# A change to a kernel

A Trainium2 kernel in raw Bass. Each change is traced through the code before it is run; then its result is given, and at the end why.

## The inputs

From the reference program:

~~~python
D_MODEL = 1024
BATCH = 1
SEQ = 512
DEPTH = 1
DEC_BATCH = 8
DEC_SEQ = 4
PAST_LEN = 256
PAGE_SIZE = 128
N_META = 16
EPS = 1e-6
D_FF = 2816
NH_M = 4
DH_M = D_MODEL // NH_M
D_M = NH_M * DH_M
CONV_W = 4
CHUNK_M = 64
NH_D = 8
DH_D = D_MODEL // (2 * NH_D)
DK_D = 2 * DH_D
DV_D = 2 * DH_D
D_D = NH_D * DV_D
ROT_DIM = DH_D // 4
ROPE_THETA = 500000.0
Q_BLOCK = 128
IN_WIDTHS = (D_M, D_M, NH_M, NH_M, NH_D * DK_D, NH_D * DK_D, D_D, D_MODEL, D_MODEL)
N_IN = sum(IN_WIDTHS)
kernel_name = "mlstm_diffattn_gated_hybrid_step"
~~~

The reference program's inputs, by name, type and shape:

~~~text
x_prompt: float32 [1, 512, 1024]
x_sample: float32 [8, 4, 1024]
cache_k: float32 [1, 20, 128, 8, 128]
cache_v: float32 [1, 20, 128, 8, 128]
page_table: int32 [8, 2]
state_C: float32 [1, 8, 4, 256, 256]
state_n: float32 [1, 8, 4, 256]
state_m: float32 [1, 8, 4]
state_conv: float32 [1, 8, 3, 1024]
meta_tokens: float32 [16, 1024]
ffn1_norm: float32 [1, 1024]
ffn1_w_gate: float32 [1, 1024, 2816]
ffn1_w_up: float32 [1, 1024, 2816]
ffn1_w_down: float32 [1, 2816, 1024]
mix_norm: float32 [1, 1024]
w_in: float32 [1, 1024, 7176]
conv_w: float32 [1, 4, 1024]
conv_b: float32 [1, 1024]
w_mq: float32 [1, 4, 256, 256]
w_mk: float32 [1, 4, 256, 256]
w_mv: float32 [1, 4, 256, 256]
b_igate: float32 [1, 4]
b_fgate: float32 [1, 4]
mlstm_norm: float32 [1, 4, 256]
lambda_q1: float32 [1, 64]
lambda_k1: float32 [1, 64]
lambda_q2: float32 [1, 64]
lambda_k2: float32 [1, 64]
subln: float32 [1, 128]
w_proj_a: float32 [1, 1024, 1024]
w_proj_b: float32 [1, 1024, 1024]
w_out: float32 [1, 1024, 1024]
ffn2_norm: float32 [1, 1024]
ffn2_w_gate: float32 [1, 1024, 2816]
ffn2_w_up: float32 [1, 1024, 2816]
ffn2_w_down: float32 [1, 2816, 1024]
final_norm: float32 [1024]
~~~

## The kernel

This version passes the check below. Parts that the changes do not touch are left out, as marked.

~~~python
from contextlib import ExitStack
import numpy as np
import concourse.bass as bass
from concourse import mybir
D = 1024
SEQ, NMETA, NB, DSEQ = 512, 16, 8, 4
PAST, PAGE = 256, 128
DFF = 2816
HM, DHM = 4, 256
HD, DHD = 8, 64
ROT, THETA = 16, 500000.0
EPS = 1e-6
LAMBDA_INIT = 0.2
NP_ = SEQ + NMETA
NS = NB * DSEQ
T = NP_ + NS
H2 = T // 2
DT = D // 128
# ... lines 19 to 26 left out
BLOCKS = [(0, 128), (128, 128), (256, 128), (384, 128), (512, 16), (NP_, NS)]
WOFF = [0, 528, 928, 1200, 1344, 1360]
EXT = 3 + NP_ + NB * 7
# ... lines 30 to 81 left out
def build(nc, ins, outs, const_ap):
# ... lines 83 to 89 left out
    with ctx:
        cursor = [16512]
        def at(name, shape, dt, offset=None):
            size = int(np.prod(shape[1:])) * 4
            if offset is None:
                offset = cursor[0]
                cursor[0] += (size + 31) // 32 * 32
            return nc.alloc_sbuf_tensor_at(name, shape, dt, offset=offset)
# ... lines 98 to 100 left out
        slots = cursor[0]
# ... lines 102 to 112 left out
        R = cursor[0]
        mlw = at("mlw", [128, 3, 2 * HM, DHM], f32, slots)
        kpage = at("kpage", [128, 2, 2, D], f32, slots)
        vpage = at("vpage", [128, 2, D], f32, slots + 16384)
        kout = at("kout", [128, 2, D], f32, slots)
        h_hi = at("h_hi", [128, FT, T], f32r, R)
        h_lo = at("h_lo", [128, FT, T], f32r, R + FT * T * 4)
        xtok = at("xtok", [112, 5, D], f32, R)
        vecs = at("vecs", [G_N, 128], f32, R + 5 * D * 4)
        lrow = at("lrow", [1, 4, DHD], f32, R + 5 * D * 4 + 512)
        lprod = at("lprod", [1, 4 * DHD], f32, R + 5 * D * 4 + 512 + 1024)
        TB4 = DT * T * 4
        RQ = R + EXT * DT * 4 + TB4
        E = at("E", [128, DT, EXT], f32, R)
        cc = at("cc", [128, DT, T], f32, R + EXT * DT * 4)
        qm = at("qm", [128, DT, T], f32, RQ)
        km = at("km", [128, DT, T], f32, RQ + TB4)
        RV = RQ + 2 * TB4
        vtok = at("vtok", [128, 6, D], f32, RV)
        RW = RV + 6 * D * 4
        rows = at("rows", [HM, 5, T], f32, RW)
        ktok = at("ktok", [128, 6, D], f32, R)
        P6 = at("P6", [128, 1392], f32, R + 6 * D * 4)
        tC = at("tC", [128, 2, T], f32, R + 6 * D * 4 + 5568)
        small2 = at("small2", [128, 512], f32, RW + 5 * T * 4)
# ... lines 138 to 141 left out
        gw_lo = at("gw_lo", [128, DT, 36], f32r, RQ + 2304)
        sconv = at("sconv", [24, D], f32, RQ + 4096)
        cvt = at("cvt", [128, DT, 27], f32, slots + 24576)
        cvo = at("cvo", [27, D], f32, slots + 24576 + 1024)
# ... lines 146 to 152 stand in the diff
        npo = at("npo", [1, D], f32, slots + 27648)
        assert slots + 27648 + 4096 <= slots_end
        hm_hi = at("hm_hi", [128, DT, T], f32r, R)
        hm_lo = at("hm_lo", [128, DT, T], f32r, R + TB4)
# ... lines 157 to 159 left out
        Pat = [at(f"Pat{i}", [128, 2, NP_], f32, R + 2 * TB4 + 2 * NP_ * 4 * i if i < 2 else slots + 24576)
# ... lines 161 to 163 left out
        Qbd = at("Qbd", [128, NB, HD, 64], f32, R + 2 * TB4)
# ... lines 165 to 169 left out
        KT = [[at(f"KT{b}{i}", [128, 4, PAST + NS], f32, o) for i, o in enumerate(where)] for b, where in
              enumerate(((slots + 24576, slots + 24576 + KT4), (R - 256 - 3 * T * 4, RW + 3328)))]
        assert slots + 24576 + 2 * KT4 <= slots_end and KT4 <= 3 * T * 4 and 3328 + KT4 <= 5 * T * 4
# ... lines 173 to 178 left out
        ps = ctx.enter_context(nc.psum_tensor("ps", [128, 8, 512], f32))
# ... lines 180 to 194 left out
        dec8 = small2[0:NB, 208:212]
        nT = small2[:, 244:308].rearrange("p (k s) -> p k s", k=2)
        qs = at("qs", [128, DT, NS], f32, slots + 31744)
# ... lines 198 to 201 left out
        def sem(name):
            return ctx.enter_context(nc.semaphore(name))
# ... lines 204 to 208 left out
        ring_full, ring_act, ring_dve = sem("ring_full"), sem("ring_act"), sem("ring_dve")
        evac = [sem(f"evac{s}") for s in range(2)]
        tile_hi, tile_lo, om_prod = sem("tile_hi"), sem("tile_lo"), sem("om_prod")
        act_step, dve_step = sem("act_step"), sem("dve_step")
# ... lines 213 to 258 left out
        def product(pe, p, j, s, bank, x_hi, x_lo, k0=0, first=True, last=True):
            pe.wait_ge(lo_done[s], j + (p.before + 1))
            for half in range(2):
                cols = slice(half * H2, (half + 1) * H2)
                for k in range(p.nk):
                    for a, (w, x) in enumerate(((w_hi, x_hi), (w_hi, x_lo), (w_lo, x_hi))):
                        mm = pe.matmul(ps[:, bank + half, 0:H2], w[s][:, k, :], x[:, k0 + k, cols],
# ... lines 266 to 268 left out
        def two(bank):
            return ps[:, bank:bank + 2, 0:H2]
        def tok(t):
            return t.rearrange("p (b n) -> p b n", b=2)
# ... lines 273 to 279 left out
        STAGES = ["load", "norm1", "up1", "down1", "norm2", "xm", "project", "states", "heads", "om",
                  "a_qkv", "rotary", "attend", "sample", "subln", "b", "out", "norm3", "up2", "down2", "last"]
        def begin(eng, name):
            for s in (pe_stage, act_stage, dve_stage):
                eng.wait_ge(s, STAGES.index(name))
        def end(eng, s):
# ... lines 286 to 293 stand in the diff
            "subln": ["a"] * HD,
            "last": ["a", "d", "a", "d", "a"],
        }
        jobs, first_job = [], {}
        for key, who in RING.items():
            first_job[key] = len(jobs)
            jobs += who
        def ring_bank(n):
            return 2 * (n % 4)
        def score_job(b):
# ... lines 304 to 309 stand in the diff
            if n >= 4:
                ring_done(pe, n - 4)
        def ring_wait(eng, n):
            eng.wait_ge(ring_full, n + 1)
            return ring_bank(n)
        def wide(bank, rows_, cols):
            return ps[0:rows_, bank:bank + 2, :].rearrange("p b n -> p (b n)")[:, 0:cols]
        in_x, in_small = sem("in_x"), sem("in_small")
        in_g, in_mlw, in_page, in_sc = sem("in_g"), sem("in_mlw"), sem("in_page"), sem("in_sc")
        in_state = [sem(f"in_state{i}") for i in range(4)]
        in_k = [sem(f"in_k{i}") for i in range(2)]
        in_v, in_n, in_trig = sem("in_v"), sem("in_n"), sem("in_trig")
        stored = sem("stored")
        st_state = [sem(f"st_state{i}") for i in range(4)]
        st_k = [sem(f"st_k{i}") for i in range(2)]
        st_c = sem("st_c")
        ones_ready, lam_row, lam_exp, lam_neg = sem("ones_ready"), sem("lam_row"), sem("lam_exp"), sem("lam_neg")
        sq_ready, sq_used, rstd_ready = sem("sq_ready"), sem("sq_used"), sem("rstd_ready")
        xt_ready, xhi_ready, xlo_done = sem("xt_ready"), sem("xhi_ready"), sem("xlo_done")
        gw_zero, ghi, glo, gates_full, gates_read = (sem("gw_zero"), sem("ghi"), sem("glo"), sem("gates_full"),
                                                     sem("gates_read"))
        xs_ready, cvt_ready, conv_ready, c_ready = sem("xs_ready"), sem("cvt_ready"), sem("conv_ready"), sem("c_ready")
        row_arg, row_fun, m_ready = sem("row_arg"), sem("row_fun"), sem("m_ready")
        qs_ready, kwb_ready = sem("qs_ready"), sem("kwb_ready")
        ct_full, ct_ready, cu_full, c_new, iq_full = sem("ct_full"), sem("ct_ready"), sem("cu_full"), sem("c_new"), sem("iq_full")
# ... lines 335 to 347 left out
        pairs = [(h, b) for h in range(HM) for b in range(NB)]
        block = ctx.enter_context(nc.Block())
        @block.sync
        def _(sp):
            xp = ins["x_prompt"][0]
            sp.dma_start(con[:, :], const_ap[:, 0:C_N]).then_inc(in_c, 16)
            sp.dma_start(xtok[0:16, 0, :], ins["meta_tokens"]).then_inc(in_x, 16)
# ... lines 355 to 358 left out
            sp.dma_start(xtok[80:112, 4, :], ins["x_sample"].rearrange("b t d -> (b t) d")).then_inc(in_x, 16)
# ... lines 360 to 363 left out
            sp.dma_start(vecs[G_CW:G_CW + 32, :],
                         ins["conv_w"][0].rearrange("j (i p) -> (j i) p", p=128)).then_inc(in_small, 16)
            sp.dma_start(vecs[G_ML:G_ML + 8, :],
                         ins["mlstm_norm"][0].rearrange("h (i p) -> (h i) p", p=128)).then_inc(in_small, 16)
            sp.dma_start(vecs[G_SUB:G_SUB + 1, :], ins["subln"]).then_inc(in_small, 16)
            for i, name in enumerate(("lambda_q1", "lambda_k1", "lambda_q2", "lambda_k2")):
                sp.dma_start(lrow[0:1, i, :], ins[name]).then_inc(in_small, 16)
            with nc.allow_non_contiguous_dma(reason="a few words"):
                sp.dma_start(bgate[:, 0:1], ins["b_igate"].rearrange("a h -> h a")).then_inc(in_small, 16)
                sp.dma_start(bgate[:, 1:2], ins["b_fgate"].rearrange("a h -> h a")).then_inc(in_small, 16)
                sp.dma_start(m0row, ins["state_m"][0].rearrange("b h -> h b")).then_inc(in_small, 16)
# ... lines 375 to 392 left out
            sp.dma_start(sconv[:, :], ins["state_conv"][0].rearrange("b j d -> (b j) d")).then_inc(in_sc, 16)
            sp.dma_start(page_sb[0:1, :], ins["page_table"].rearrange("b g -> (b g)").unsqueeze(0)).then_inc(in_page, 16)
            begin(sp, "project")
            for i, name in enumerate(("w_mv", "w_mq", "w_mk")):
                sp.dma_start(mlw[:, i, :, :], ins[name][0].rearrange("h (k p) n -> p (h k) n", p=128)).then_inc(in_mlw, 16)
# ... lines 398 to 406 left out
            sp.dma_start(nst[:, :, :], ins["state_n"][0]).then_inc(in_n, 16)
            sp.dma_start(nrow[:, :], ins["state_n"][0].rearrange("b h d -> (b h) d")).then_inc(in_n, 16)
# ... lines 409 to 427 left out
            for i in range(4):
                sp.wait_ge(st_state[i], 16 * len(pairs) // 4)
# ... lines 430 to 435 left out
            sp.dma_start(trig[:, :, :], const_ap[:, C_COS:C_ALL].rearrange("p (c t) -> p c t", c=2)).then_inc(in_trig, 16)
            stream(p_qkv)
            for part in range(2):
                for i, (t0, n) in enumerate(BLOCKS):
                    ring_done(sp, first_job["rotary"] + 16 + 6 * part + i)
                    if part == 0:
                        dst = v_prompt[0, 0, t0:t0 + n] if i < 5 else v_sample[0].rearrange("b t h d -> (b t) h d")
                        sp.dma_start(dst.rearrange("t h d -> t (h d)"), vtok[0:n, i, :]).then_inc(stored, 16)
# ... lines 444 to 450 left out
            def page(b, g):
                return bass.ds(sp.value_load(page_sb[0:1, 2 * b + g:2 * b + g + 1], min_val=0, max_val=N_POOL - 1), 1)
            def load_k(b):
                if b >= 2:
                    sp.wait_ge(ring_full, score_job(b - 2) + 4)
                for g in range(2):
# ... lines 457 to 466 stand in the diff
            load_v(0)
            load_k(2)
            for b in range(1, NB):
                if b + 2 < NB:
                    load_k(b + 2)
# ... lines 472 to 477 left out
            for t in range(5):
# ... lines 479 to 481 left out
                elif t < 4:
# ... lines 483 to 488 left out
        def _(pe):
            def transpose(out, in_, k):
                return pe.transpose(out, in_, con[0:k, C_ID:C_ID + k])
            def transpose8(n, in_of, nt, k=128):
                for i in range(DT):
                    mm = transpose(ps[0:nt, ring_bank(n) + i // 4, 128 * (i % 4):128 * (i % 4) + 128], in_of(i), k)
                mm.then_inc(ring_full, 1)
# ... lines 496 to 527 left out
            for i in range(DT):
# ... lines 529 to 532 left out
                mm.then_inc(ring_full, 1)
# ... lines 534 to 538 left out
            pe.matmul(ps[:, ring_bank(DT) + 1, 0:1], ones[0:1, :], lam2[:, 2:3], start=True, stop=True).then_inc(ring_full, 1)
# ... lines 540 to 570 left out
            mm.then_inc(ring_full, 1)
            n += 1
            pe.wait_ge(in_mlw, 48)
            for blk, (t0, nt) in enumerate(BLOCKS):
# ... lines 575 to 583 left out
                mm.then_inc(ring_full, 1)
# ... lines 585 to 591 left out
            for blk, (t0, nt) in enumerate(BLOCKS):
                for w, r in enumerate((1, 0)):
                    transpose(ps[0:nt, ring_bank(n), 8 * blk + 4 * w:8 * blk + 4 * w + 4], rows[:, r, t0:t0 + nt], HM)
            transpose(ps[0:NB, ring_bank(n), 64:68], wlast, HM)
# ... lines 596 to 598 left out
            mm.then_inc(ring_full, 1)
            n += 1
            for i in range(DT):
                h, m = i // 2, i % 2
                pe.wait_ge(c_ready, 2 * h + 2)
                for w in range(2):
                    ring_free(pe, n)
                    for half in range(2):
                        for k in range(2):
                            mm = pe.matmul(ps[:, ring_bank(n) + half, 0:H2],
                                           mlw[:, 1 + w, 2 * h + k, 128 * m:128 * m + 128],
                                           cc[:, 2 * h + k, half * H2:(half + 1) * H2], start=k == 0, stop=k == 1)
                    mm.then_inc(ring_full, 1)
                    n += 1
            ring_done(pe, n - 1)
            for blk, (t0, nt) in enumerate(BLOCKS):
                ring_free(pe, n)
                transpose8(n, lambda i: km[:, i, t0:t0 + nt], nt)
                n += 1
            end(pe, pe_stage)
            begin(pe, "states")
            pe.wait_ge(in_n, 32)
            for k in range(2):
                mm = transpose(ps[:, ring_bank(n), 32 * k:32 * k + 32], nrow[:, 128 * k:128 * k + 128], NS)
# ... lines 623 to 628 stand in the diff
                    pe.wait_ge(ct_ready, n - 1)
                for vt in range(2):
                    for kt in range(2):
                        c0 = kt * DHM + vt * 128
                        mm = transpose(ps[:, n % 2, c0:c0 + 128], Cb[:, n % 4, vt, 128 * kt:128 * kt + 128], 128)
                mm.then_inc(ct_full, 1)
                if n >= 2:
                    pe.wait_ge(c_new, n - 1)
                if b == 0:
# ... lines 638 to 653 stand in the diff
            mm.then_inc(nn_full, 1)
            for h in range(HM):
                if h >= 1:
# ... lines 657 to 663 stand in the diff
                mm.then_inc(cf_full, 1)
            pe.wait_ge(n_new, 1)
            for half in range(2):
                for blk in range(5):
                    nt = BLOCKS[blk][1]
                    mm = pe.matmul(ps[0:1, 4 + half, :], ones[0:nt, 0:1],
                                   ktok[0:nt, blk, 512 * half:512 * half + 512], start=blk == 0, stop=blk == 4)
# ... lines 671 to 673 left out
            for h in range(HM):
# ... lines 675 to 684 left out
                def score(out, blk, q0, nq):
                    t0, nt = BLOCKS[blk]
                    for k in range(2):
                        mm = pe.matmul(out, km[:, 2 * h + k, t0:t0 + nt], qm[:, 2 * h + k, q0:q0 + nq],
# ... lines 689 to 692 left out
                for blk in range(1, 6):
                    t0, nt = BLOCKS[blk]
# ... lines 695 to 742 left out
            for i in range(2 * DT):
# ... lines 744 to 747 left out
                mm.then_inc(ring_full, 1)
# ... lines 749 to 758 left out
            def scores(g):
# ... lines 760 to 769 left out
                for m in range(2):
# ... lines 771 to 778 left out
                    c0 = q0 if i < 4 else 248
# ... lines 780 to 821 left out
            def sample_scores(b):
                n = score_job(b)
                pe.wait_ge(in_k[b % 2], 32 * (b // 2 + 1))
                for g in range(2):
                    for q in range(2):
                        ring_free(pe, n)
                        for i in range(4):
                            hh = 4 * q + i
                            mm = transpose(ps[:, ring_bank(n), 128 * i:128 * i + 128],
                                           kpage[:, b % 2, g, 128 * hh:128 * hh + 128], 128)
                        mm.then_inc(ring_full, 1)
# ... lines 833 to 835 left out
                for hh in range(HD):
                    pe.matmul(ps[0:64, ring_bank(n), 0:PAST + NS], Qbd[:, b, hh, :], KT[b % 2][hh // 4][:, hh % 4, :],
                              start=hh == 0, stop=hh == HD - 1)
                pe.matmul(ps[0:64, ring_bank(n), PAST:PAST + NS], con[0:64, C_ID:C_ID + 64],
                          con[0:64, C_WM + 28 - 4 * b:C_WM + 60 - 4 * b], start=False, stop=True,
                          skip_group_check=True).then_inc(ring_full, 1)
            def sample_output(b):
# ... lines 843 to 846 left out
                    nk = 128 if g < 2 else NS
                    mm = pe.matmul(ps[0:nk, ring_bank(n), NS * g:NS * g + NS], Psm[:, b % 2, 128 * g:128 * g + nk],
                                   con[0:64, C_SA:C_SA + NS], start=True, stop=True)
                mm.then_inc(ring_full, 1)
                n += 1
                ring_free(pe, n)
                ring_done(pe, n - 1)
                pe.wait_ge(in_v, 32 * (b + 1))
# ... lines 855 to 861 stand in the diff
            for b in range(NB + 1):
                if b < NB:
                    sample_scores(b)
                if b >= 1:
# ... lines 866 to 869 left out
            for h in range(HD):
# ... lines 871 to 875 left out
                mm.then_inc(ring_full, 1)
# ... lines 877 to 901 left out
        def _(act):
            def copy(out, in_, scale=1.0):
                return act.activation(out, in_, ACT.Copy, scale=scale)
# ... lines 905 to 907 left out
            def norm(r, final=False):
# ... lines 909 to 913 left out
                act.activation(tok(rstd[:, :]), two(4), ACT.Ln, bias=con[:, C_EPS:C_EPS + 1],
                               scale=1.0 / D).then_inc(rstd_ready, 1)
                act.wait_ge(rstd_ready, 2 * r + 1)
                act.activation(rstd[:, :], rstd[:, :], ACT.Exp, scale=-0.5).then_inc(rstd_ready, 1)
                if not final:
                    for i in range(DT):
                        act.wait_ge(xt_ready, DT * r + i + 1)
                        copy(xn_hi[:, i, :], t2[i % 2][:, :]).then_inc(xhi_ready, 1)
            def gated(p, func, to_hi):
                act.activation(small[0:1, 60:61], con[0:1, 0:1], func)
                def body(j, q, jn):
# ... lines 925 to 927 left out
                    act.activation(tok(tA[:, :]), two(0), func).then_inc(evac[0], 1)
                    prepare(q, jn, 1)
                    if to_hi is not None:
                        act.wait_ge(evac[1], j + (p.ev0 + 1))
                        copy(dyn(to_hi, j), tok(tB[:, :])).then_inc(tile_hi, 1)
# ... lines 933 to 960 left out
            for i in range(DT):
                if jobs[i] == "a":
                    b = ring_wait(act, i)
                    copy(X[:, i, 0:448], ps[:, b, 0:448])
                    copy(X[:, i, 448:560], ps[:, b + 1, 0:112]).then_inc(ring_act, 1)
# ... lines 966 to 974 left out
            gated(up1, ACT.Silu, h_hi)
# ... lines 976 to 982 left out
            copy(gw_hi[:, :, :], gw[:, :, :]).then_inc(ghi, 1)
            end(act, act_stage)
            begin(act, "xm")
            def xm_out(j):
                e = E[:, bass.ds(j * 2, 1), :].rearrange("p o n -> p (o n)")
                copy(e[:, 3:3 + H2], ps[:, 0, 0:H2])
                copy(e[:, 3 + H2:3 + NP_], ps[:, 1, 0:NP_ - H2])
                copy(e[:, 3 + NP_:EXT].rearrange("p (b s) -> p b s", s=7)[:, :, 3:7],
                     ps[:, 1, NP_ - H2:H2].rearrange("p (b t) -> p b t", t=DSEQ)).then_inc(evac[0], 1)
            plain(p_xm, xm_out)
            end(act, act_stage)
            begin(act, "project")
            n = first_job["project"]
# ... lines 996 to 1000 left out
            act.activation(rows[:, 0, :], rows[:, 0, :], ACT.Exp).then_inc(row_fun, 1)
            act.activation(wrow, wrow, ACT.Exp).then_inc(row_fun, 1)
            for m in range(1, 8):
                if jobs[n + m] == "a":
# ... lines 1005 to 1016 stand in the diff
            copy(nT, ps[:, b, 0:64].rearrange("p (k s) -> p k s", k=2)).then_inc(ring_act, 1)
            for n in range(len(pairs)):
                act.wait_ge(ct_full, n + 1)
                if n >= 2:
                    act.wait_ge(iq_full, n - 1)
                copy(CT[:, n % 2, :, :].rearrange("p a b -> p (a b)"), ps[:, n % 2, :]).then_inc(ct_ready, 1)
            act.wait_ge(iq_full, len(pairs))
            copy(inter.rearrange("p i s -> p (i s)"), ps[:, 6, 0:256])
            for h in range(HM):
# ... lines 1026 to 1028 left out
                copy(cpo[:, :, :].rearrange("p a b -> p (a b)"), ps[:, 7, :]).then_inc(c_fin, 1)
            end(act, act_stage)
            begin(act, "heads")
            for h in range(HM):
# ... lines 1033 to 1035 left out
                copy(tok(tA[:, :]), two(0)).then_inc(bc_ready, 1)
                act.wait_ge(bc_full, 2 * h + 2)
                act.activation(tok(rstd[:, :]), two(0), ACT.Exp).then_inc(bc_ready, 1)
# ... lines 1039 to 1054 left out
            def om_body(j, q, jn):
                for s in range(2):
# ... lines 1057 to 1059 left out
                    act.activation(tok(t2[s][:, :]), two(2 * s), ACT.Sigmoid).then_inc(evac[s], 1)
                    act.wait_ge(om_prod, j * 2 + (s + 1))
                    copy(dyn(hm_hi, j * 2 + s), tok(t2[s][:, :])).then_inc(ohi_ready, 1)
# ... lines 1063 to 1067 left out
            plain(p_qkv, lambda j: copy(dyn(qkv, j * 2), two(0)).then_inc(evac[0], 1))
            end(act, act_stage)
            begin(act, "rotary")
            for m in range(12):
                n = first_job["rotary"] + 16 + m
                if jobs[n] == "a":
                    blk = m % 6
                    nt = BLOCKS[blk][1]
                    b = ring_wait(act, n)
                    if m >= 8:
                        act.wait_ge(st_k[blk % 2], 16 * (blk // 2))
                    copy(vtok[0:nt, blk, :] if m < 6 else kout[0:nt, blk % 2, :], wide(b, nt, D)).then_inc(ring_act, 1)
            end(act, act_stage)
            begin(act, "attend")
            for g in range(5 * HD + 3):
# ... lines 1083 to 1099 left out
                if g >= 3 and (g - 3) % 5 == 4:
# ... lines 1101 to 1103 left out
                    copy(qkv[:, h, SPLIT:NP_], ps[:, 7, 0:NP_ - SPLIT]).then_inc(o_ready, 1)
            end(act, act_stage)
            begin(act, "sample")
            for b in range(NB):
                n = score_job(b)
                for g in range(2):
                    bank = ring_wait(act, n + 2 * g)
                    copy(KT[b % 2][0][:, :, 128 * g:128 * g + 128],
                         ps[:, bank, :].rearrange("p (h n) -> p h n", h=4)).then_inc(ring_act, 1)
                act.wait_ge(smax_ready, b + 1)
                if b >= 2:
                    act.wait_ge(ring_full, value_job(b - 2) + 1)
                c = 3 * (b % 2)
                act.activation(Psm[:, b % 2, :], ps[0:64, ring_bank(n + 4), 0:PAST + NS], ACT.Exp,
                               bias=srm[:, c:c + 1], accum_out=srm[:, c + 1:c + 2]).then_inc(ring_act, 1)
            end(act, act_stage)
            begin(act, "subln")
            for h in range(HD + 1):
                if h < HD:
                    if h >= 2:
                        act.wait_ge(ring_full, first_job["subln"] + h - 1)
                    act.activation(t2[h % 2][:, :], qkv[:, h, :], ACT.Square).then_inc(osq_ready, 1)
                if h >= 1:
                    m = h - 1
                    bank = ring_wait(act, first_job["subln"] + m)
                    if m >= 1:
                        act.wait_ge(on_ready, m)
                    act.activation(tok(rstd[:, :]), two(bank), ACT.Ln, bias=con[:, C_EPS:C_EPS + 1],
                                   scale=1.0 / 128).then_inc(ring_act, 1)
# ... lines 1133 to 1135 left out
                    copy(o_hi[:, m, :], qkv[:, m, :]).then_inc(xhi_ready, 1)
# ... lines 1137 to 1156 left out
            for t in range(5):
                n = first_job["last"] + t
                if jobs[n] == "a":
                    copy(xtok[:, t, :], wide(ring_wait(act, n), 112, D)).then_inc(ring_act, 1)
        @block.vector
        def _(v):
            steps = [0]
            def link(ins_):
                steps[0] += 1
                ins_.then_inc(dve_step, 1)
                v.wait_ge(dve_step, steps[0])
# ... lines 1168 to 1186 left out
            def up(p, lo_of):
                def body(j, q, jn):
# ... lines 1189 to 1192 left out
                    v.tensor_tensor(tok(tB[:, :]), two(2), tok(tA[:, :]), ALU.mult).then_inc(evac[1], 1)
# ... lines 1194 to 1216 left out
            for i in range(DT):
                if jobs[i] == "d":
                    b = ring_wait(v, i)
                    v.tensor_copy(X[:, i, 0:448], ps[:, b, 0:448])
                    v.tensor_copy(X[:, i, 448:560], ps[:, b + 1, 0:112]).then_inc(ring_dve, 1)
# ... lines 1222 to 1229 left out
            b = ring_wait(v, DT)
# ... lines 1231 to 1233 left out
            v.scalar_tensor_tensor(mv, con[0:64, C_M1:C_M1 + 1], neglam[0:64, :], con[0:64, C_M0:C_M0 + 1],
                                   ALU.mult, ALU.add).then_inc(ring_dve, 1)
# ... lines 1236 to 1255 left out
            def xm_body(j, q, jn):
# ... lines 1257 to 1262 left out
                v.tensor_copy(e[:, 3 + NP_:EXT].rearrange("p (b s) -> p b s", s=7)[:, :, 3:7],
                              ps[:, 3, NP_ - H2:H2].rearrange("p (b t) -> p b t", t=DSEQ)).then_inc(evac[1], 1)
            loop(v, p_xm, xm_body)
            end(v, dve_stage)
            begin(v, "project")
            n = first_job["project"]
            r = [rows[:, i, :] for i in range(5)]
            v.wait_ge(gates_full, 1)
            v.tensor_scalar(tok(r[4]), ps[0:4, 4:6, 0:H2], bgate[:, 0:1], None, ALU.add).then_inc(gates_read, 1)
            v.tensor_copy(tok(r[0]), ps[32:36, 4:6, 0:H2]).then_inc(gates_read, 1)
# ... lines 1273 to 1278 stand in the diff
            def sam(x):
                return x[:, NP_:T].rearrange("p (b t) -> p b t", t=DSEQ)
            v.wait_ge(gates_read, 2)
            link(v.tensor_scalar(r[0], r[0], bgate[:, 1:2], None, ALU.add))
            link(v.tensor_scalar(r[1], r[0], 0.0, None, ALU.min))
            v.scalar_tensor_tensor(r[2], r[1], 2.0, r[0], ALU.mult, ALU.subtract).then_inc(row_arg, 1)
            link(v.memset(r[3], 1.0))
            v.memset(sam(r[3])[:, :, 0:1], 0.0)
            v.wait_ge(row_fun, 2)
            link(v.tensor_tensor(r[1], r[1], r[2], ALU.subtract))
            link(v.tensor_tensor_scan(r[0], r[3], r[1], 0.0, ALU.mult, ALU.add))
            link(v.tensor_tensor(r[1], r[4], r[0], ALU.subtract))
            v.tensor_copy(r[2], r[1])
            link(v.memset(r[3], 0.0))
            v.memset(sam(r[3])[:, :, 0:1], NEG)
            link(v.tensor_tensor(sam(r[2])[:, :, 0], sam(r[1])[:, :, 0], m0row, ALU.max))
            link(v.tensor_tensor_scan(r[4], r[3], r[2], 0.0, ALU.add, ALU.max))
            link(v.tensor_tensor(r[3], r[0], r[4], ALU.add))
            v.tensor_copy(mout[:, 0:1], r[3][:, NP_ - 1:NP_])
            v.tensor_copy(mout[:, 1:9], sam(r[3])[:, :, DSEQ - 1]).then_inc(m_ready, 1)
            v.tensor_scalar(r[2], r[4], -1.0, None, ALU.mult)
            v.tensor_tensor(wrow.rearrange("p (b t) -> p b t", t=DSEQ),
                            m0row.unsqueeze(2).to_broadcast([HM, NB, DSEQ]), sam(r[4]), ALU.subtract)
            v.tensor_scalar(r[0][:, 0:NP_], r[1][:, 0:NP_], r[4][:, NP_ - 1:NP_], None, ALU.subtract)
            v.tensor_tensor(sam(r[0]), sam(r[1]), sam(r[4])[:, :, DSEQ - 1:DSEQ].to_broadcast([HM, NB, DSEQ]),
# ... lines 1304 to 1321 stand in the diff
                    w = gcol[:, G_CW + 8 * j + i:G_CW + 8 * j + i + 1]
                    for k, o in enumerate(outs_):
                        x = E[:, i, j:j + NP_] if k == 0 else es[:, i, :, j:j + DSEQ]
                        if j == 0:
                            c = v.tensor_scalar(o, x, w, gcol[:, G_CB + i:G_CB + i + 1], ALU.mult, ALU.add)
                        else:
                            c = v.scalar_tensor_tensor(o, x, w, o, ALU.mult, ALU.add)
# ... lines 1329 to 1337 stand in the diff
                                wide(bank, nt, D).rearrange("p (h d) -> p h d", h=HM),
                                acol[0:nt, blk, 1, :].unsqueeze(2).to_broadcast([nt, HM, DHM]),
# ... lines 1340 to 1345 stand in the diff
            ring_done(v, first_job["states"])
            for h in range(HM):
                c = v.tensor_tensor(nqs[:, 2 * h:2 * h + 2, :].rearrange("p k (b t) -> p k b t", t=DSEQ),
                                    qs[:, 2 * h:2 * h + 2, :].rearrange("p k (b t) -> p k b t", t=DSEQ),
                                    nT.rearrange("p k (b h) -> p k b h", h=HM)[:, :, :, h:h + 1].to_broadcast([128, 2, NB, DSEQ]),
                                    ALU.mult)
            c.then_inc(qs_ready, 1)
            link(v.tensor_tensor(nst[:, :, :], nst[:, :, :], dec8.unsqueeze(2).to_broadcast([NB, HM, DHM]), ALU.mult))
            for n, (h, b) in enumerate(pairs):
# ... lines 1355 to 1361 stand in the diff
                v.wait_ge(cu_full, n + 1)
                st = Cb[:, n % 4, :, :].rearrange("p a b -> p (a b)")
                v.scalar_tensor_tensor(st, st, wbc[:, h, DSEQ * b + DSEQ - 1:DSEQ * b + DSEQ], ps[:, 2 + n % 2, :],
                                       ALU.mult, ALU.add).then_inc(c_new, 1)
            v.wait_ge(nn_full, 1)
            v.tensor_tensor(nst[:, :, :].rearrange("p h d -> p (h d)"), nst[:, :, :].rearrange("p h d -> p (h d)"),
                            wide(4, NB, D), ALU.add).then_inc(n_new, 1)
            v.wait_ge(nf_full, 1)
            v.tensor_copy(npo[:, :], wide(4, 1, D)).then_inc(n_fin, 1)
            end(v, dve_stage)
            begin(v, "heads")
            for h in range(HM):
# ... lines 1374 to 1376 left out
                for blk, (t0, nt) in enumerate(BLOCKS):
# ... lines 1378 to 1382 left out
                for blk, (t0, nt) in enumerate(BLOCKS):
# ... lines 1384 to 1386 left out
                link(c)
                for blk, (t0, nt) in enumerate(BLOCKS):
# ... lines 1389 to 1421 left out
            def om_body(j, q, jn):
                for s in range(2):
                    prepare(q, jn, s)
                    v.wait_ge(evac[s], j + (p_om.ev0 + 1))
                    v.tensor_tensor(tok(t2[s][:, :]), tok(t2[s][:, :]), dyn(qm, j * 2 + s), ALU.mult).then_inc(om_prod, 1)
# ... lines 1427 to 1432 left out
            def a_body(j, q, jn):
# ... lines 1434 to 1436 left out
                v.tensor_tensor(dyn(M, j), two(2), tok(tA[:, :]), ALU.mult).then_inc(evac[1], 1)
# ... lines 1438 to 1440 left out
            def qkv_body(j, q, jn):
# ... lines 1442 to 1444 left out
                v.tensor_copy(dyn(qkv, j * 2 + 1), two(2)).then_inc(evac[1], 1)
# ... lines 1446 to 1448 left out
            v.wait_ge(in_trig, 16)
            cos, sin = trig[:, 0, :], trig[:, 1, :]
            for i in range(2 * DT):
                bank = ring_wait(v, first_job["rotary"] + i)
                v.tensor_tensor(tok(t2[i % 2][:, :]), two(bank), tok(sin), ALU.mult).then_inc(ring_dve, 1)
                link(v.tensor_tensor(qkv[:, i, :], qkv[:, i, :], cos, ALU.mult))
                v.tensor_tensor(qkv[:, i, :], qkv[:, i, :], t2[i % 2][:, :], ALU.add).then_inc(rot_ready, 1)
            for m in range(12):
                n = first_job["rotary"] + 16 + m
                if jobs[n] == "d":
                    blk = m % 6
                    nt = BLOCKS[blk][1]
                    bank = ring_wait(v, n)
                    if m >= 8:
                        v.wait_ge(st_k[blk % 2], 16 * (blk // 2))
                    v.tensor_copy(vtok[0:nt, blk, :] if m < 6 else kout[0:nt, blk % 2, :], wide(bank, nt, D)).then_inc(ring_dve, 1)
# ... lines 1465 to 1516 left out
            for b in range(NB + 1):
# ... lines 1518 to 1523 left out
                if b < NB:
                    n = score_job(b)
                    for g in range(2):
                        bank = ring_wait(v, n + 2 * g + 1)
                        v.tensor_copy(KT[b % 2][1][:, :, 128 * g:128 * g + 128],
                                      ps[:, bank, :].rearrange("p (h n) -> p h n", h=4)).then_inc(ring_dve, 1)
                    bank = ring_wait(v, n + 4)
                    c = 3 * (b % 2)
                    v.reduce_max(srm[:, c:c + 1], ps[0:64, bank, 0:PAST + NS], AX.X, negate=True).then_inc(smax_ready, 1)
                if b >= 1:
                    n = value_job(b - 1)
                    bank = ring_wait(v, n)
                    v.tensor_copy(AT3[:, (b - 1) % 2, 0:2, :], ps[:, bank, 0:64].rearrange("p (g s) -> p g s", g=2))
                    v.tensor_copy(AT3[0:NS, (b - 1) % 2, 2, :], ps[0:NS, bank, 64:96]).then_inc(ring_dve, 1)
                    bank = ring_wait(v, n + 1)
                    v.tensor_copy(qkv[:, 0:DT, NP_ + 4 * b - 4:NP_ + 4 * b],
                                  ps[:, bank, 0:32].rearrange("p (h t) -> p h t", t=DSEQ)).then_inc(ring_dve, 1)
# ... lines 1541 to 1551 left out
            def b_body(j, q, jn):
# ... lines 1553 to 1556 left out
                v.tensor_tensor(tok(tB[:, :]), two(2), tok(tA[:, :]), ALU.mult).then_inc(tile_lo, 1)
                v.wait_ge(tile_lo, j * 2 + (p_b.lo0 + 1))
                v.tensor_tensor(tok(tB[:, :]), tok(tB[:, :]), dyn(M, j), ALU.add).then_inc(evac[1], 1)
# ... lines 1560 to 1566 left out
            def wo_body(j, q, jn):
                for s in range(2):
                    prepare(q, jn, s)
                    v.wait_ge(mm_done[s], j + (p_wo.before + 1))
                    v.tensor_tensor(dyn(X, j * 2 + s), two(2 * s), dyn(X, j * 2 + s), ALU.add).then_inc(evac[s], 1)
# ... lines 1572 to 1584 left out
            for t in range(5):
                n = first_job["last"] + t
                if jobs[n] == "d":
                    v.tensor_copy(xtok[:, t, :], wide(ring_wait(v, n), 112, D)).then_inc(ring_dve, 1)
# ... lines 1589 to 1610 left out
~~~

## The check

Each version is built for the chip and then run in the instruction-level simulator with its race detector on. The run must end, and the outputs must be finite and agree with the reference within bounds. A version can fail by a data race, a semaphore race, a deadlock, NaN or inf, wrong values, a read of memory that it has not written, or a refusal by the build. The simulator fills memory that was never written with NaN and refuses most reads of bytes that still belong to an earlier tile.

## Change 1, to the kernel above

~~~diff
--- before.py
+++ after.py
@@ -146,7 +146,7 @@
         xs = at("xs", [128, DT, NS], f32, slots + 24576 + 1024 + 4096)
         Cb = at("Cb", [128, 4, 2, DHM], f32, slots)
         CT = at("CT", [128, 2, 2, DHM], f32, slots + 8192)
-        kwb = at("kwb", [NS, NB, DHM], f32, slots + 12288)
+        kwb = at("kwb", [128, NB, DHM], f32, slots + 12288)
         nst = at("nst", [NB, HM, DHM], f32, slots + 20480)
         nrow = at("nrow", [NS, DHM], f32, slots + 24576)
         cpo = at("cpo", [128, 2, DHM], f32, slots + 25600)
@@ -286,8 +286,8 @@
             eng.drain().then_inc(s, 1)
         RING = {
             "load": ["a" if i % 2 else "d" for i in range(DT)] + ["d"],
-            "project": (["d"] + ["a", "a", "d", "a", "d", "a"] + ["a"] + ["d"]
-                        + ["a", "d"] * DT + ["d"] * 6),
+            "project": (["d"] + ["a"] * 6 + ["a"] + ["d"]
+                        + ["a", "a"] * DT + ["d"] * 6),
             "states": ["a"],
             "rotary": ["d"] * 16 + ["a", "d"] * 6,
             "sample": ["a", "d", "a", "d", "a"] + ["a", "d", "a", "d", "a", "d", "d"] * (NB - 1) + ["d", "d"],
@@ -304,6 +304,8 @@
             return first_job["sample"] + (7 * b - 2 if b else 0)
         def value_job(b):
             return first_job["sample"] + (7 * b + 10 if b < NB - 1 else 7 * NB - 2)
+        def v_pages(b):
+            return kpage[:, NB % 2, :, :] if b == NB - 1 else vpage
         def ring_done(eng, n):
             eng.wait_ge(ring_act if jobs[n] == "a" else ring_dve, jobs[:n + 1].count(jobs[n]))
         def ring_free(pe, n):
@@ -457,10 +459,12 @@
                     sp.dma_start(kpage[:, b % 2, g, :], ins["cache_k"][0][page(b, g)]
                                  .rearrange("o t h d -> (o t) (h d)")).then_inc(in_k[b % 2], 16)
             def load_v(b):
-                if b >= 1:
+                if b == NB - 1:
+                    sp.wait_ge(ring_full, score_job(b - 1) + 4)
+                elif b >= 1:
                     sp.wait_ge(ring_full, value_job(b - 1) + 2)
                 for g in range(2):
-                    sp.dma_start(vpage[:, g, :], ins["cache_v"][0][page(b, g)]
+                    sp.dma_start(v_pages(b)[:, g, :], ins["cache_v"][0][page(b, g)]
                                  .rearrange("o t h d -> (o t) (h d)")).then_inc(in_v, 16)
             load_k(0)
             load_k(1)
@@ -623,6 +627,15 @@
             mm.then_inc(ring_full, 1)
             ring_done(pe, n)
             pe.wait_ge(qs_ready, 1)
+            def state_q(n):
+                h, b = pairs[n]
+                pe.wait_ge(ct_ready, n + 1)
+                for vt in range(2):
+                    for kt in range(2):
+                        c0 = NS * (2 * h + vt) + DSEQ * b
+                        mm = pe.matmul(ps[:, 6, c0:c0 + DSEQ], CT[:, n % 2, kt, 128 * vt:128 * vt + 128],
+                                       qs[:, 2 * h + kt, DSEQ * b:DSEQ * b + DSEQ], start=kt == 0, stop=kt == 1)
+                mm.then_inc(iq_full, 1)
             for n, (h, b) in enumerate(pairs):
                 pe.wait_ge(in_state[n % 4], 16 * (n // 4 + 1))
                 if n >= 2:
@@ -638,16 +651,12 @@
                     pe.wait_ge(kwb_ready, h + 1)
                 for vt in range(2):
                     mm = pe.matmul(ps[:, 2 + n % 2, DHM * vt:DHM * vt + DHM],
-                                   vtok[0:NS, 5, DHM * h + 128 * vt:DHM * h + 128 * vt + 128],
+                                   vtok[:, 5, DHM * h + 128 * vt:DHM * h + 128 * vt + 128],
                                    kwb[:, b, :], start=True, stop=True)
                 mm.then_inc(cu_full, 1)
-                pe.wait_ge(ct_ready, n + 1)
-                for vt in range(2):
-                    for kt in range(2):
-                        c0 = NS * (2 * h + vt) + DSEQ * b
-                        mm = pe.matmul(ps[:, 6, c0:c0 + DSEQ], CT[:, n % 2, kt, 128 * vt:128 * vt + 128],
-                                       qs[:, 2 * h + kt, DSEQ * b:DSEQ * b + DSEQ], start=kt == 0, stop=kt == 1)
-                mm.then_inc(iq_full, 1)
+                if n >= 1:
+                    state_q(n - 1)
+            state_q(len(pairs) - 1)
             for half in range(2):
                 mm = pe.matmul(ps[0:NB, 4 + half, :], con[0:NS, C_BM:C_BM + NB],
                                ktok[0:NS, 5, 512 * half:512 * half + 512], start=True, stop=True)
@@ -657,7 +666,7 @@
                     pe.wait_ge(c_fin, h)
                 for vt in range(2):
                     for blk in range(5):
-                        nt = BLOCKS[blk][1]
+                        nt = 128
                         mm = pe.matmul(ps[:, 7, DHM * vt:DHM * vt + DHM],
                                        vtok[0:nt, blk, DHM * h + 128 * vt:DHM * h + 128 * vt + 128],
                                        ktok[0:nt, blk, DHM * h:DHM * h + DHM], start=blk == 0, stop=blk == 4)
@@ -855,7 +864,7 @@
                 for hh in range(HD):
                     for g in range(3):
                         nk = 128 if g < 2 else NS
-                        w = vpage[:, g, 128 * hh:128 * hh + 128] if g < 2 else vtok[0:NS, 5, 128 * hh:128 * hh + 128]
+                        w = v_pages(b)[:, g, 128 * hh:128 * hh + 128] if g < 2 else vtok[0:NS, 5, 128 * hh:128 * hh + 128]
                         mm = pe.matmul(ps[:, ring_bank(n), DSEQ * hh:DSEQ * hh + DSEQ], w,
                                        AT3[0:nk, b % 2, g, DSEQ * hh:DSEQ * hh + DSEQ], start=g == 0, stop=g == 2)
                 mm.then_inc(ring_full, 1)
@@ -1005,12 +1014,17 @@
                     b = ring_wait(act, n + m)
                     nt = BLOCKS[m - 1][1] if m < 7 else 27
                     copy(vtok[0:nt, m - 1, :] if m < 7 else cvo[:, :], wide(b, nt, D)).then_inc(ring_act, 1)
-            for i in range(DT):
-                act.wait_ge(conv_ready, i + 1)
-                act.activation(cc[:, i, :], cc[:, i, :], ACT.Silu).then_inc(c_ready, 1)
-            for i in range(DT):
-                b = ring_wait(act, n + 9 + 2 * i)
-                copy(tok(qm[:, i, :]), two(b)).then_inc(ring_act, 1)
+            for h in range(HM + 1):
+                if h < HM:
+                    for i in (2 * h, 2 * h + 1):
+                        act.wait_ge(conv_ready, i + 1)
+                        act.activation(cc[:, i, :], cc[:, i, :], ACT.Silu).then_inc(c_ready, 1)
+                if h >= 1:
+                    for i in (2 * h - 2, 2 * h - 1):
+                        b = ring_wait(act, n + 9 + 2 * i)
+                        copy(tok(qm[:, i, :]), two(b)).then_inc(ring_act, 1)
+                        b = ring_wait(act, n + 10 + 2 * i)
+                        copy(tok(km[:, i, :]), two(b), DHM ** -0.5).then_inc(ring_act, 1)
             end(act, act_stage)
             begin(act, "states")
             b = ring_wait(act, first_job["states"])
@@ -1273,6 +1287,7 @@
             es = E[:, :, 3 + NP_:EXT].rearrange("p i (b s) -> p i b s", s=7)
             b = ring_wait(v, n)
             v.tensor_copy(es[:, :, :, 0:3], ps[:, b, 0:192].rearrange("p (i b j) -> p i b j", i=DT, j=3)).then_inc(ring_dve, 1)
+            v.memset(vtok[:, 4:6, :], 0.0)
             v.tensor_copy(xs[:, :, :].rearrange("p i (b t) -> p i b t", t=DSEQ), es[:, :, :, 3:7]).then_inc(xs_ready, 1)
             v.tensor_copy(cvt[:, :, 0:3], E[:, :, NP_:NP_ + 3])
             v.tensor_copy(cvt[:, :, 3:27].rearrange("p i (b j) -> p i b j", j=3), es[:, :, :, 4:7]).then_inc(cvt_ready, 1)
@@ -1304,18 +1319,6 @@
                             ALU.subtract).then_inc(row_arg, 1)
             v.wait_ge(m_ready, 1)
             v.tensor_scalar(r[3], r[3], -1.0, None, ALU.mult)
-            for m in range(1, 7):
-                if jobs[n + m] == "d":
-                    bank = ring_wait(v, n + m)
-                    nt = BLOCKS[m - 1][1]
-                    v.tensor_copy(vtok[0:nt, m - 1, :], wide(bank, nt, D)).then_inc(ring_dve, 1)
-            bank = ring_wait(v, n + 8)
-            a32 = small2[:, 0:48]
-            v.tensor_copy(a32[:, 0:32], ps[:, bank, 0:32])
-            v.tensor_copy(a32[0:16, 32:40], ps[0:16, bank, 32:40])
-            v.tensor_copy(a32[0:NS, 40:48], ps[0:NS, bank, 40:48])
-            v.tensor_copy(dec8, ps[0:NB, bank, 64:68])
-            v.tensor_copy(small2[:, 80:208], ps[:, bank + 1, 0:128]).then_inc(ring_dve, 1)
             for i in range(DT):
                 outs_ = (cc[:, i, 0:NP_], cc[:, i, NP_:T].rearrange("p (b t) -> p b t", t=DSEQ))
                 for j in range(4):
@@ -1329,9 +1332,16 @@
                     if j < 3:
                         link(c)
                 c.then_inc(conv_ready, 1)
-            for i in range(DT):
-                bank = ring_wait(v, n + 10 + 2 * i)
-                v.tensor_scalar(tok(km[:, i, :]), two(bank), DHM ** -0.5, None, ALU.mult).then_inc(ring_dve, 1)
+                if i == 3:
+                    bank = ring_wait(v, n + 8)
+                    a32 = small2[:, 0:48]
+                    v.tensor_copy(a32[:, 0:32], ps[:, bank, 0:32])
+                    v.tensor_copy(a32[0:16, 32:40], ps[0:16, bank, 32:40])
+                    v.tensor_copy(a32[0:NS, 40:48], ps[0:NS, bank, 40:48])
+                    v.tensor_copy(dec8, ps[0:NB, bank, 64:68])
+                    v.tensor_copy(small2[:, 80:208], ps[:, bank + 1, 0:128]).then_inc(ring_dve, 1)
+            v.wait_ge(conv_ready, DT)
+            link(v.memset(ktok[:, 4, :], 0.0))
             for blk, (t0, nt) in enumerate(BLOCKS):
                 bank = ring_wait(v, n + 25 + blk)
                 v.tensor_tensor(ktok[0:nt, blk, :].rearrange("p (h d) -> p h d", h=HM),
@@ -1340,6 +1350,8 @@
                                 ALU.mult).then_inc(ring_dve, 1)
             end(v, dve_stage)
             begin(v, "states")
+            v.memset(kwb[32:64, :, :], 0.0)
+            v.memset(kwb[64:128, :, :], 0.0)
             link(v.tensor_tensor(qs[:, :, :].rearrange("p (h k) s -> p h k s", k=2),
                                  qm[:, :, NP_:T].rearrange("p (h k) s -> p h k s", k=2),
                                  wbc.unsqueeze(2).to_broadcast([128, HM, 2, NS]), ALU.mult))
@@ -1355,7 +1367,7 @@
                 if b == 0:
                     if h >= 1:
                         v.wait_ge(cu_full, NB * h)
-                    v.tensor_tensor(kwb[:, :, :],
+                    v.tensor_tensor(kwb[0:NS, :, :],
                                     ktok[0:NS, 5, DHM * h:DHM * h + DHM].unsqueeze(1).to_broadcast([NS, NB, DHM]),
                                     con[0:NS, C_BM:C_BM + NB].unsqueeze(2).to_broadcast([NS, NB, DHM]),
                                     ALU.mult).then_inc(kwb_ready, 1)
~~~

### Trace

1. The hunks in order.
- kwb: 32 to 128 partitions, bytes slots+12288 to slots+20480.
- RING "project": jobs n+1 to n+6 and all q/k jobs go to ACT.
- `v_pages`: V of b=7 goes to kpage slot 0.
- `load_v`: new wait for b=7, on `ring_full`; `in_v` increments kept.
- `state_q`: the bank 6 matmuls trail by one pair.
- State matmul over 128 rows of vtok block 5 and kwb.
- Final-state matmul with nt=128 for blocks 0 to 4.
- Value matmul reads `v_pages(b)`.
- ACT loop: Silu by head, then q and k copies.
- DVE: memset of vtok blocks 4 and 5.
- DVE: the vtok copies go; the n+8 evacuation moves to i==3; km scaling goes; `v.wait_ge(conv_ready, DT)` and a memset of `ktok[:, 4, :]` are added.
- DVE: memsets of kwb[32:64] and kwb[64:128]; the product writes kwb[0:NS].

2. kwb. It shares bytes with mlw (slots to slots+24576), last read in "project". The memsets follow `begin(v, "states")`, which waits for PE, ACT and DVE to end that stage. nst starts at slots+20480, exactly at kwb's end. The starts 32 (32 rows) and 64 (64 rows) cover rows 32 to 127. The `link` on qs completes after both memsets on the strict-FIFO DVE queue, and `kwb_ready` follows it, so rows 32 to 127 are zero before PE reads them.

3. RING counts. Old: 1+6+1+1+16+6 = 31; new is the same, so later job numbers hold. ACT evacuates n+1 to n+7, then n+9, n+10, n+11 onward, in job order, which matches the counts in `ring_done`. DVE takes n, n+8, n+25 to n+30, also in order.

4. Can this ring hang? PE job n+9 needs `c_ready` 2 and n+5 freed. Job n+12 needs n+8 freed, which DVE does after conv i=3. Job n+13 needs `c_ready` 4, hence `conv_ready` 4, incremented before the i==3 block. ACT does Silu 0 to 3, then copies n+9 to n+12. Last trip, h=4: only copies of i=6 and 7, jobs n+21 to n+24. No cycle appears.

5. vtok memset against the ACT copy into `vtok[0:16, 4, :]`. Job n is released before the memset, so the ring alone does not order them. On ACT, the Exp of `rows[:, 0, :]` stands ahead of the copies and consumes DVE's last subtract, which increments `row_arg` after the memset on the same queue. The matching wait is among left-out lines (996 to 1000); the Exp's operand requires it. For block 5, `xs_ready` is incremented after the memset too. Nothing against it is visible.

6. Widened operands. vtok rows 16 to 127 of block 4 and 32 to 127 of block 5 are zeroed by that memset; kwb by step 2; ktok block 4 needs the new ktok memset. Blocks 0 to 3 already have 128 rows. So the values contracted are right if the ktok memset is placed safely.

7. Where does `ktok[:, 4, :]` lie? ktok is at R with 4096 bytes per block: block 4 is R+16384 to R+20480. E is at R, EXT = 3+528+56 = 587, so E holds 587·8·4 = 18784 bytes. cc starts at R+18784, with 2240 bytes per i. The memset therefore covers the tail of E and R+18784 to R+20480, the first 1696 bytes (424 columns) of `cc[:, 0, :]`.

8. Who still uses `cc[:, 0, :]`? ACT rewrites it in place with Silu after `conv_ready` 1, then PE reads it for h=0 as `cc[:, 2 * h + k, ...]` with k=0: four jobs, n+9 to n+12 (i=0 and 1, w=0 and 1).

9. What holds DVE back? After conv i=3 it waits `ring_wait(v, n + 8)`, which only shows that PE finished the job before these four. Conv i=4 to 7 waits on its own `link`. Then `v.wait_ge(conv_ready, DT)` waits on DVE's own eight increments; it orders the memset after DVE's E reads and cc writes, not after any ACT or PE instruction. No `c_ready` and no `ring_full` above n+9 is awaited. The wait that used to cover the first overwrite of this region, `ring_wait(v, n + 25 + blk)`, stands below the memset, and the removed km loop had waited for n+10 to n+24 as well.

10. Could another edge order it? Releasing n+8 by DVE lets PE go on to n+12; that edge runs from DVE to PE, before the memset. Nothing returns from PE's jobs n+9 to n+12 to DVE. The Trainium skill's overview says that engines run in parallel and that unsynchronised access to the same memory is a real hazard. So a DVE write and PE reads (and ACT's Silu write) of the same SBUF bytes are unordered on every schedule. Conv i=4 to 7 may give PE time to finish, but time is not an order.

11. V pages. K for b=6 sits in kpage slot 0; its four transposing jobs are finished at `ring_full` score_job(6)+4, and no load of b=8 follows, so the slot is free. But score_job(6)+4 is first+44, while load_v(6) waits for value_job(5)+2 = first+47. If load_v(7) follows load_v(6), as the loop suggests (the call is left out), it starts at once.

12. Then PE's wait for b=6, `in_v` 32·7 = 224, starts from 192 with four DMAs in flight on one semaphore. Increments of b=7 could meet it. The Trainium skill's DMA page warns that two DMAs in flight sharing a semaphore can satisfy a wait before the earlier lands. This is a second fault, in a much later stage.

13. `state_q`. CT slot n%2 is rewritten by ACT only after `iq_full` n-1, which state_q(n-2) supplies during trip n-1. At trip n PE needs `ct_ready` n for state_q(n-1), from ACT's copy of n-1; that needs `iq_full` n-2, supplied at trip n-2. The tail call gives `iq_full` 32. No hang.

14. Weighing. The ktok memset over live cc bytes is unordered with PE and ACT whatever the schedule, and "project" precedes "sample", so it is met before the `in_v` ambiguity. Wrong values might follow, but the race itself is the certain and earliest fault. The forecast is a data race on SBUF.

Verdict before the run: it fails with a data race (chance of passing: 4 in 100).

### Result

The version failed with a data race.

~~~text
RaceCondition: Single-core race (core 0)
WRITE(ktok_81) without proper synchronization with prior op READ(cc_76) which is PE instruction #3768, but this WRITE is only synchronized with PE instructions through #3755.
Prior Instruction I-2329 :  PE Matmult wait:S[ring_dve]>=7 out=[dt.float32@ps_set+1024:[[4096, 128], [1, 280]]] in=[dt.float32@cc_76_set:[[4480, 128], [1, 280]], dt.float32@mlw_65_set+4224:[[6144, 128], [1, 128]]] start_tensor_calc=True stop_tensor_calc=False tile_size=(128, 128) tile_position=(0, 0) 
Current Instruction I-8147 : DVE Memset wait:S[conv_ready]>=8 out=[dt.float32@ktok_81_set+4096:[[6144, 128], [1, 1024]]] mode=Const constant=0  update:S[dve_step]++1
~~~

## Trying a fix

Steps 7 to 10 found this. READ(cc_76) is job n+12: `mlw_65_set+4224` selects w=1, k=0, m=1, and `ring_dve` 7 frees n+8. Current I-8147 zeroes ktok block 4 knowing only `conv_ready` 8. Waiting for n+25 supplies PE's missing edge; step 12's `in_v` slip is mended too.

~~~diff
--- before.py
+++ after.py
@@ -462,4 +462,5 @@
                 if b == NB - 1:
                     sp.wait_ge(ring_full, score_job(b - 1) + 4)
+                    sp.wait_ge(in_v, 32 * b)
                 elif b >= 1:
                     sp.wait_ge(ring_full, value_job(b - 1) + 2)
@@ -1342,4 +1343,5 @@
                     v.tensor_copy(small2[:, 80:208], ps[:, bank + 1, 0:128]).then_inc(ring_dve, 1)
             v.wait_ge(conv_ready, DT)
+            ring_wait(v, n + 25)
             link(v.memset(ktok[:, 4, :], 0.0))
             for blk, (t0, nt) in enumerate(BLOCKS):
~~~

PE issues n+25 after every q/k job, and its bank is freed by ACT, so the new wait orders all cc reads without a cycle. SP waits for 224 on `in_v` before load_v(7) adds to it; load_v(6) likely precedes, so that ends. The main risk is a later refill of kpage bytes in left-out lines, which may not wait for the last value job. Chance of passing: 80 in 100.

The patched version passed the check.

The run confirms the two waits together; the patched version was not run on a chip, and neither wait was tested alone. The first cures the race, asking more than the memset needs: of `cc` it writes only bytes of `cc[:, 0, :]`, which job n+12 reads last. The `ktok` loop just below waits for n+25 in any case. The second gives up any overlap of the last two V loads; a semaphore for b=7 alone would keep it. "knowing only `conv_ready` 8" is too narrow: the message also grants PE "through #3755". The load order and the feared kpage refill were guesses at left-out lines.

## Why change 1 failed

The rule comes from the message: a write needs an ordering edge from the earlier read of the same bytes. A count of the writer's own increments, such as `conv_ready`, gives none from another engine.

In the kernel before the change, the `km` loop's `ring_wait(v, n + 10 + 2 * i)` reached job n+24, the last reader of `cc`, before `ktok` was written. ACT's Silu was covered too, because PE waits for `c_ready` first.

A chip has the same hazard: the Trainium skill's architecture overview says that engines run in parallel and that unsynced concurrent access to the same memory is a real hazard. Whether timing would corrupt data there was not tested.

The trace in hindsight. The forecast was right. Steps 7 to 10 decided it: the 1696-byte overlap, job n+12 among the readers, and the self-fed `conv_ready` wait all hold. Step 5 rested on left-out ACT waits, and step 11 on the left-out `load_v` call order. The first result settles the `ktok` doubt only; that run stopped before "sample", so no run showed the `in_v` fault of step 12. In the patched version SP waits for 224 on `in_v` before the b=7 loads, so their increments come after those that PE's wait for b=6 counts.

To carry over. When a loop that waited on another engine is moved away and a new write into aliased bytes takes its place, check that some wait before the write orders it after every earlier access to those bytes, directly or through another engine; a wait on the writer's own increments alone adds no such order.
